# A change to a kernel

A Trainium2 kernel in Tile for eight cores. Each change is traced through the code before it is run; then its result is given, and at the end why.

## The inputs

From the reference program:

~~~python
D_MODEL = 1024
BATCH = 1
SEQ = 1024
DEPTH = 1
CHUNK = 64
D_MIX = D_MODEL
SB_HEADS = 8
SB_HEAD_DIM = 64
D_SB = SB_HEADS * SB_HEAD_DIM
CONV_GROUPS = 8
D_CONV = D_MIX - D_SB
CONV_WIDTH = 3
Q_BLOCK = 128
D_IN_PROJ = 3 * D_SB + 3 * D_CONV
PEER_HEADS = 8
N_KEYS = 128
N_EXPERTS = N_KEYS * N_KEYS
D_KEY = 256
D_HALF = D_KEY // 2
TOPK_HALF = 16
TOPK = 16
TOKEN_BLOCK = 128
EPS = 1e-6
kernel_name = "hymba_stickbreak_shortconv_peer_block"
_drawn_inputs = setup_float32
def setup_float32(seed: int = 0) -> dict:
    key = jax.random.key(0)
    ks = jax.random.split(key, 16)
    f32 = jnp.float32
    def gain(k, n):
        return (1.0 + 0.02 * jax.random.normal(k, (DEPTH, n))).astype(f32)
    return {
        "x": jax.random.normal(ks[0], (BATCH, SEQ, D_MODEL), f32),
        "norm1_g": gain(ks[1], D_MODEL),
        "w_in": jax.random.normal(ks[2], (DEPTH, D_MODEL, D_IN_PROJ), f32) * D_MODEL ** -0.5,
        "q_norm_g": gain(ks[3], SB_HEAD_DIM),
        "k_norm_g": gain(ks[4], SB_HEAD_DIM),
        "conv_w": jax.random.normal(ks[5], (DEPTH, CONV_WIDTH, D_CONV), f32) * CONV_WIDTH ** -0.5,
        "sb_out_g": gain(ks[6], D_SB),
        "conv_out_g": gain(ks[7], D_CONV),
        "w_out": jax.random.normal(ks[8], (DEPTH, D_MIX, D_MODEL), f32) * D_MIX ** -0.5,
        "norm2_g": gain(ks[9], D_MODEL),
        "peer_w_q": jax.random.normal(ks[10], (DEPTH, D_MODEL, PEER_HEADS * D_KEY), f32) * D_MODEL ** -0.5,
        "peer_sub_keys": jax.random.normal(ks[11], (DEPTH, 2, N_KEYS, D_HALF), f32) * D_HALF ** -0.5,
        "peer_u": jax.random.normal(ks[12], (DEPTH, N_EXPERTS, D_MODEL), f32) * D_MODEL ** -0.5,
        "peer_v": jax.random.normal(ks[13], (DEPTH, N_EXPERTS, D_MODEL), f32) * 0.5,
    }
def setup_float32(seed=0):
    import zlib
    import numpy as np
    out = dict(_drawn_inputs(seed))
    spreads = {}
    factors = {'q_norm_g': 11.161,
     'k_norm_g': 15.521,
     'conv_out_g': 2.81,
     'sb_out_g': 5.178,
     'norm2_g': 3.55}
    for name, (base, spread) in spreads.items():
        noise = np.random.default_rng([zlib.crc32(name.encode()), seed]).standard_normal(out[name].shape)
        drawn = base * np.exp(spread * noise) if base else spread * noise
        out[name] = __import__('jax').numpy.asarray(drawn.astype(out[name].dtype))
    for name, factor in factors.items():
        out[name] = (out[name] * factor).astype(out[name].dtype)
    return out
def setup_inputs():
    return {k: jnp.asarray(v).astype(jnp.bfloat16) for k, v in setup_float32(0).items()}
~~~

## The kernel

This version passes the check below.

~~~python
from concourse import mybir, bass
AF = mybir.ActivationFunctionType
OP = mybir.AluOpType
AX = mybir.AxisListType
BF = mybir.dt.bfloat16
F16 = mybir.dt.float16
F32 = mybir.dt.float32
I32 = mybir.dt.int32
GROUPS = [list(range(8))]
EPS = 1e-6
KB = 1024
NH = 2
TH = 512
TO = 64
BIG = 1.0e30
def input_shard_spec():
    cores = ("core_a", "core_b", "hbm")
    return {"peer_u": (None, cores, None), "peer_v": (None, cores, None)}
def kernel(tc, ins, outs):
    nc = tc.nc
    pid = nc.sync.partition_id()
    pida = nc.scalar.partition_id()
    x = ins["x"][0]
    out = outs[0][0]
    E = mybir.EngineType
    big_cm = tc.sbuf_pool(name="big", bufs=1)
    nrm_cm = tc.sbuf_pool(name="nrm", bufs=1)
    ps_cm = tc.psum_pool(name="ps", bufs=8)
    with big_cm as big, nrm_cm as nrm, ps_cm as psp:
        def bt(shape, dt, off, name):
            return big.tile(shape, dt, name=name, offset=off)
        turn = {}
        def rt(shape, dt, offs, name):
            turn[name] = turn.get(name, -1) + 1
            return bt(shape, dt, offs[turn[name] % len(offs)], name)
        def ps(shape=(128, 512), dt=F32, name="b", tag="b"):
            return psp.tile(list(shape), dt, name=name, tag=tag, bufs=3 if tag == "u" else 5)
        def bcast(dst, src, **kw):
            with tc.collective(replica_groups=GROUPS, shared_outs=[dst], sems=1) as cc:
                (r,) = cc.sems
                inc = cc.remote_dma_broadcast_einops(dst, src, remote_sem=r, **kw)
                cc.wait_inc(r, inc, acquire=[dst])
        g1t = nrm.tile([8, 128], BF, name="g1t")
        nc.scalar.dma_start(out=g1t[:], in_=ins["norm1_g"][0].rearrange("(a p) -> a p", p=128))
        xT = bt([128, 8, 1024], BF, 112 * KB, "xT")
        wraw = bt([128, 6, 8, 64], BF, 144 * KB, "wraw")
        wi = ins["w_in"][0].rearrange("(a p) (g c) -> p a g c", p=128, g=6)
        def load_x(n, d):
            nc.sync.dma_start_transpose(out=xT[:, d:d + 2, n * 512:(n + 1) * 512], in_=x[n * 512:(n + 1) * 512, d * 128:(d + 2) * 128])
        for i in range(6):
            nc.scalar.dma_start(out=wraw[:, i], in_=wi[:, :, i, bass.ds(pida * 64, 64)])
            if i < 4:
                load_x(0, 2 * i)
        pidp = nc.gpsimd.partition_id()
        gt = nrm.tile([31, 128], BF, name="gt")
        nc.vector.memset(gt[:], 0.0)
        nc.gpsimd.dma_start(out=gt[16:17, 0:64], in_=ins["q_norm_g"][:, :])
        nc.gpsimd.dma_start(out=gt[17:18, 0:64], in_=ins["k_norm_g"][:, :])
        nc.gpsimd.dma_start(out=gt[28:31, 0:64], in_=ins["conv_w"][0][:, bass.ds(pidp * 64, 64)])
        nc.gpsimd.dma_start(out=gt[0:8, :], in_=ins["norm2_g"][0].rearrange("(a p) -> a p", p=128))
        nc.gpsimd.dma_start(out=gt[8:16, 0:64], in_=ins["sb_out_g"][0].rearrange("(a p) -> a p", p=64))
        nc.gpsimd.dma_start(out=gt[8:16, 64:128], in_=ins["conv_out_g"][0].rearrange("(a p) -> a p", p=64))
        for d in range(0, 8, 2):
            load_x(1, d)
        UT = [bt([128, 8, 1024], BF, 16 * KB * e, f"UT{e}") for e in range(2)]
        def load_u(e, d):
            nc.sync.dma_start_transpose(out=UT[e][:, d:d + 2, :],
                                        in_=ins["peer_u"][0][e * 1024:(e + 1) * 1024, d * 128:(d + 2) * 128])
        wout = bt([128, 8, 1024], BF, 32 * KB, "wout")
        for d in range(0, 8, 2):
            load_u(0, d)
        kT = nrm.tile([128, 2, 128], BF, name="keysT")
        for j in range(2):
            nc.sync.dma_start_transpose(out=kT[:, j, :], in_=ins["peer_sub_keys"][0, j])
        for r in range(0, 8, 4):
            for half in range(2):
                nc.sync.dma_start(out=wout[half * 64:half * 64 + 64, r:r + 4],
                                  in_=ins["w_out"][0][half * 512 + r * 64:half * 512 + (r + 4) * 64, :].rearrange("(r p) d -> p r d", p=64))
        xoT = []
        for h in range(NH):
            t = bt([128, 8, TO], BF, (144 + h) * KB, f"xoT{h}")
            nc.sync.dma_start(out=t[:], in_=xT[:, :, bass.ds(pid * TO + h * TH, TO)])
            xoT.append(t)
        wq = nrm.tile([128, 8, 256], BF, name="wq")
        ones = nrm.tile([128, 128], BF, name="ones")
        nc.vector.memset(ones[:], 1.0)
        blk = nrm.tile([128, 128], BF, name="blk")
        nc.vector.memset(blk[:], 0.0)
        nc.vector.memset(blk[0:64, 0:64], 1.0)
        nc.vector.memset(blk[64:128, 64:128], 1.0)
        idb = nrm.tile([128, 128], BF, name="idb")
        nc.gpsimd.affine_select(out=idb[:], in_=ones[:], pattern=[[1, 128]], base=0,
                                channel_multiplier=-1, compare_op=OP.is_equal, fill=0.0)
        tri = nrm.tile([128, 128], BF, name="tri")
        nc.gpsimd.affine_select(out=tri[:], in_=ones[:], pattern=[[-1, 128]], base=0,
                                channel_multiplier=1, compare_op=OP.is_gt, fill=0.0)
        hid = nrm.tile([128, 128], BF, name="hid")
        nc.gpsimd.tensor_tensor(hid[:], tri[:], idb[:], op=OP.add)
        nc.gpsimd.tensor_scalar(hid[:], hid[:], -BIG, None, op0=OP.mult)
        idf = nrm.tile([128, 128], F32, name="idf")
        nc.gpsimd.tensor_copy(idf[:], idb[:])
        iot = nrm.tile([128, 128], I32, name="iot")
        nc.gpsimd.iota(iot[:], pattern=[[1, 128]], base=0, channel_multiplier=0)
        iotc = nrm.tile([128, 50], I32, name="iotc")
        segs = []
        off = 0
        for a in range(8):
            nb = 16 // (a + 1)
            segs.append((a, off, nb))
            nc.gpsimd.iota(iotc[:, off:off + nb], pattern=[[1, nb]], base=a * 16, channel_multiplier=0)
            off += nb
        nc.gpsimd.iota(iotc[:, off:off + 8], pattern=[[16, 8]], base=8 * 16, channel_multiplier=0)
        tail_off = off
        iotm = nrm.tile([128, 128, 16], BF, name="iotm")
        nc.gpsimd.tensor_copy(iotm[:], iot[:].unsqueeze(2).to_broadcast([128, 128, 16]))
        sel = nrm.tile([128, 4, 128], BF, name="sel")
        nc.gpsimd.memset(sel[:], 0.0)
        def fill_sel():
            nc.vector.tensor_reduce(out=sel[:, 0, 0:16], in_=idb[:].rearrange("p (r i) -> p i r", i=16), axis=AX.X, op=OP.max)
            for m in range(1, 4):
                nc.vector.tensor_copy(sel[:, m, 32 * m:32 * m + 16], sel[:, 0, 0:16])
        epsc = nrm.tile([128, 1], F32, name="epsc")
        nc.vector.memset(epsc[:], EPS)
        pre = nrm.tile([128, 1], F32, name="pre")
        nc.scalar.activation(pre[:], epsc[:], AF.Sqrt)
        warm = ps(name="warm", tag="u")
        N2 = [slice(0, 512), slice(512, 1024)]
        pj = [[ps(name=f"pj{g}{n}", tag="b" if n == 0 else "u") for n in range(2)] for g in range(3)]
        pcs = ps([128, 2, 4, 4], F32, name="pc")
        pc = [pcs[:, 0], pcs[:, 1]]
        wg = [bt([128, 8, 128], F16, (64 + 2 * g) * KB, f"wg{g}") for g in range(3)]
        sq = [bt([128, 1024], BF, (80 + 2 * d) * KB, f"sq{d}") for d in range(8)]
        g1c = nrm.tile([128, 8], F32, name="g1c")
        gc = nrm.tile([128, 31], F32, name="gc")
        gqk = nrm.tile([128, 1], F32, name="gqk")
        def project_one(n, d, g):
            nc.tensor.matmul(pj[g][n][:], wg[g][:, d, :], xT[:, d, N2[n]], start=(d == 0), stop=(d == 7))
        def project(n, d):
            for g in range(3):
                project_one(n, d, g)
        def column_squares(n):
            step = 2 - n
            for j in range(4):
                for d in range(step - 1, 8, step):
                    c = n * 512 + j * 128
                    nc.tensor.matmul(pc[n][:, j, 0:1], sq[d][:, c:c + 128], ones[:, 0:1], start=(d == step - 1), stop=(d == 7))
        def square_x(n, d):
            nc.vector.tensor_tensor(sq[d][:, N2[n]], xT[:, d, N2[n]], xT[:, d, N2[n]], op=OP.mult)
        def load_phase():
            for _ in range(6):
                nc.tensor.matmul(warm[:], ones[:], ones[:, 0:1].to_broadcast([128, 512]), start=True, stop=True)
            g1p = ps([128, 8], BF, "g1p", "b")
            nc.tensor.transpose(g1p[:], g1t[:], idb[0:8, 0:8])
            nc.vector.tensor_copy(g1c[:], g1p[:])
            for i in range(6):
                nc.vector.tensor_tensor(wg[i // 2][:, :, (i % 2) * 64:(i % 2) * 64 + 64], wraw[:, i],
                                        g1c[:].unsqueeze(2).to_broadcast([128, 8, 64]), op=OP.mult)
                if 1 <= i <= 4:
                    for d in (2 * i - 2, 2 * i - 1):
                        square_x(0, d)
                    nc.vector.tensor_tensor(sq[d][:, 0:512], sq[d][:, 0:512], sq[d - 1][:, 0:512], op=OP.add)
            for d in range(8):
                project_one(0, d, 0)
            column_squares(0)
        def gains():
            gp = ps([128, 31], BF, "gp")
            nc.tensor.transpose(gp[:], gt[:], idb[0:31, 0:31])
            nc.vector.tensor_copy(gc[:], gp[:])
            nc.vector.scalar_tensor_tensor(gqk[0:64], gc[0:64, 16:17], 8.0, gc[0:64, 17:18], op0=OP.mult, op1=OP.mult)
            nc.gpsimd.tensor_copy(gob[:], gc[:, 8:16].unsqueeze(2).to_broadcast([128, 8, TO]))
        def rsqrt(dst, xin, tmp):
            nc.vector.tensor_scalar(dst.bitcast(I32), xin.bitcast(I32), -0.5, float(0x5f3759df), op0=OP.mult, op1=OP.add)
            for _ in range(2):
                nc.vector.scalar_tensor_tensor(tmp, dst, -0.5, xin, op0=OP.mult, op1=OP.mult)
                nc.vector.tensor_tensor(tmp, tmp, dst, op=OP.mult)
                nc.vector.scalar_tensor_tensor(dst, tmp, 1.5, dst, op0=OP.add, op1=OP.mult)
        H = slice(64, 128)
        L = slice(0, 64)
        f = []
        for n in range(2):
            o4 = 48 * KB + 8 * KB * n
            f.append(dict(
                sqk=bt([128, 512], BF, (182 + n) * KB, f"sqk{n}"),
                rr=nrm.tile([128, 3, 4], F32, name=f"rr{n}"),
                rk=nrm.tile([128, 4], F32, name=f"rk{n}"),
                wide=bt([128, 4, 2, 64], F32, o4, f"wide{n}"),
                qf=bt([64, 512], F32, o4 + 2 * KB, f"qf{n}"),
                iv=bt([64, 512], F32, o4 + 4 * KB, f"iv{n}"),
                iv2=bt([64, 512], F32, o4 + 6 * KB, f"ivq{n}"),
                q=bt([64, 512], F16, (176 + n) * KB, f"qT{n}"),
                k=bt([64, 512], F16, (178 + n) * KB, f"kN{n}"),
                vx=bt([128, 512], BF, (180 + n) * KB, f"vx{n}"),
                bc=bt([128, 512], BF, (150 + n) * KB, f"bc{n}"),
                v=bt([128, 4, 64], BF, 72 * KB + 512 * n, f"vs{n}"),
                u0=bt([128, 512], F32, 160 * KB + 8 * KB * n, f"u0{n}"),
                u=bt([128, 514], F32, 162 * KB + 8 * KB * n, f"uu{n}"),
                y=bt([128, 512], F32, 164 * KB + 8 * KB * n + 512, f"y{n}"),
                mixed=bt([128, TH], BF, (73 + n) * KB, f"mixed{n}")))
        mixed = [f[n]["mixed"] for n in range(2)]
        def squares(n):
            t = f[n]
            nc.scalar.activation(t["sqk"][:], pj[0][n][:], AF.Square)
            for j in range(4):
                nc.tensor.matmul(pc[n][:, j, 1:3], t["sqk"][:, j * 128:(j + 1) * 128], blk[:, 0:128:64], start=True, stop=True)
        def evac_k(n):
            nc.vector.tensor_copy(f[n]["k"][:], pj[0][n][H])
        def evac_vbc(n):
            nc.scalar.copy(f[n]["vx"][:], pj[1][n][:])
            nc.scalar.copy(f[n]["bc"][:], pj[2][n][:])
            nc.gpsimd.tensor_tensor(f[n]["u0"][L], f[n]["vx"][H], f[n]["bc"][H], op=OP.mult)
        def evac_q(n):
            nc.scalar.activation(f[n]["qf"][:], pj[0][n][L], AF.Identity, scale=gqk[L])
        def norms(n):
            t = f[n]
            rr = t["rr"]
            rx = rr if n == 0 else nrm.tile([128, 3, 4], F32, name="rx")
            nc.vector.tensor_scalar(rx[:, 0], pc[n][:, :, 0], 1.0 / 1024, EPS, op0=OP.mult, op1=OP.add)
            for i in (1, 2):
                nc.vector.scalar_tensor_tensor(rx[:, i], rx[:, 0], 64 * EPS, pc[n][:, :, i], op0=OP.mult, op1=OP.add)
            if n == 0:
                nc.scalar.activation(rr[:], rr[:], AF.Sqrt)
                nc.vector.reciprocal(rr[:], rr[:])
                nc.scalar.activation(pre[:], epsc[:], AF.Softplus)
            else:
                rs = nrm.tile([128, 3, 4], F32, name="rs")
                rsqrt(rr[:], rx[:], rs[:])
            nc.vector.tensor_copy(t["wide"][:], rr[:, 0:2].rearrange("p i j -> p j i").unsqueeze(3).to_broadcast([128, 4, 2, 64]))
            nc.vector.tensor_scalar(t["rk"][:], rr[:, 2], -1.0, None, op0=OP.mult)
        def scaled(n):
            t = f[n]
            wide = t["wide"]
            row = ps(name="row")
            for j in range(4):
                nc.tensor.matmul(row[:, j * 128:(j + 1) * 128], wide[:, j].rearrange("p i c -> p (i c)"), idf[:], start=True, stop=True)
            nc.vector.tensor_tensor(t["q"][:], t["qf"][:], row[H], op=OP.mult)
            nc.scalar.copy(t["iv"][:], row[L])
            nc.scalar.activation(t["iv2"][:], row[L], AF.Square)
        def evac_v(n):
            t = f[n]
            vp = ps([128, 4, 64], BF, "vp")
            for j in range(4):
                nc.tensor.transpose(vp[:, j, :], t["vx"][L, j * 128:(j + 1) * 128], idb[0:64, 0:64])
            nc.vector.tensor_tensor(t["v"][:], vp[:], t["rr"][:, 0].unsqueeze(2).to_broadcast([128, 4, 64]), op=OP.mult)
        def conv_a(n):
            t = f[n]
            u = t["u"]
            nc.gpsimd.tensor_tensor(u[L, 2:514], t["u0"][L], t["iv2"][:], op=OP.mult)
            if n == 0:
                nc.gpsimd.memset(u[L, 0:2], 0.0)
            else:
                nc.gpsimd.tensor_copy(u[L, 0:2], f[0]["u"][L, 512:514])
            nc.gpsimd.tensor_scalar(t["y"][L], u[L, 2:514], gc[L, 30:31], None, op0=OP.mult)
            nc.gpsimd.tensor_tensor(t["u0"][L], t["bc"][L], t["iv"][:], op=OP.mult)
        def conv_tap(n, w):
            t = f[n]
            u, y = t["u"], t["y"]
            nc.vector.scalar_tensor_tensor(y[L], u[L, w:512 + w], gc[L, 28 + w:29 + w], y[L], op0=OP.mult, op1=OP.add)
        def conv_out(n):
            t = f[n]
            nc.vector.tensor_tensor(t["mixed"][H, :], t["y"][L], t["u0"][L], op=OP.mult)
        l2 = [bt([128, 512], F32, (96 + 2 * j) * KB, f"l2{j}") for j in range(8)]
        at = [dict(S=None, z={}, cols={}, a={}, o=None) for _ in range(2)]
        def att_z(q, j):
            A = at[q]
            c0 = max(0, 128 * j - 512 * q)
            N = 512 - c0
            A["cols"][j] = (c0, N)
            diag = j >= 4 * q
            z = ps(name="z")
            nc.tensor.matmul(z[:, :N], f[j // 4]["k"][:, (j % 4) * 128:(j % 4) * 128 + 128], f[q]["q"][:, c0:512],
                             start=True, stop=not diag)
            if diag:
                nc.tensor.matmul(z[:, 0:128], idb[:], hid[:], start=False, stop=True)
            A["z"][j] = z
        def att_step(q, j):
            A = at[q]
            c0, N = A["cols"][j]
            z, S = A["z"][j], A["S"]
            sp = rt([128, 512], F16, [128 * KB, 129 * KB, 75 * KB, 76 * KB], "sp")
            nc.scalar.activation(sp[:, c0:512], z[:, :N], AF.Softplus, scale=f[j // 4]["rr"][:, 2, j % 4:j % 4 + 1])
            nc.scalar.activation(l2[j][:, :N], z[:, :N], AF.Softplus, scale=f[j // 4]["rk"][:, j % 4:j % 4 + 1])
            C = ps(name="C")
            nc.tensor.matmul(C[:, :N], tri[:], sp[:, c0:512], start=True, stop=(S is None))
            if S is not None:
                c0p = A["c0p"]
                nc.tensor.matmul(C[:, c0p - c0:N], ones[:], S[:, c0p:512], start=False, stop=True)
            if j > 0:
                S2 = rt([128, 512], BF, [131 * KB, 132 * KB, 133 * KB], "S")
                if S is None:
                    nc.vector.tensor_copy(S2[:, c0:512], sp[:, c0:512])
                else:
                    if c0p > c0:
                        nc.vector.tensor_copy(S2[:, c0:c0p], sp[:, c0:c0p])
                    nc.vector.tensor_tensor(S2[:, c0p:512], sp[:, c0p:512], S[:, c0p:512], op=OP.add)
                A["S"] = S2
                A["c0p"] = c0
            nc.vector.tensor_tensor(l2[j][:, :N], l2[j][:, :N], C[:, :N], op=OP.add)
        def att_exp(q, j):
            A = at[q]
            c0, N = A["cols"][j]
            a = rt([128, 512], BF, [134 * KB, 135 * KB, 130 * KB, 77 * KB], "a")
            nc.scalar.activation(a[:, c0:512], l2[j][:, :N], AF.Exp, scale=-1.0)
            A["a"][j] = a
        def att_o(q, j):
            A = at[q]
            c0, N = A["cols"][j]
            if A["o"] is None:
                A["o"] = ps(name="o")
            nc.tensor.matmul(A["o"][0:64, c0:512], f[j // 4]["v"][:, j % 4, :], A["a"][j][:, c0:512], start=(j == 0), stop=(j == 4 * q + 3))
        def attend(q):
            nc.vector.tensor_copy(mixed[q][0:64, :], at[q]["o"][0:64, :])
        gob = nrm.tile([128, 8, TO], BF, name="gob")
        h2T = [bt([128, 8, 8, TO], BF, (64 + 8 * h) * KB, f"h2T{h}") for h in range(NH)]
        x1n = [bt([128, 1024], F32, (176 + 4 * h) * KB, f"x1n{h}") for h in range(NH)]
        x1q = bt([128, 8, 4, 32], F32, 184 * KB, "x1p")
        nc.gpsimd.memset(x1q[:], 0.0)
        x1p = [x1q, x1q]
        po = [{} for _ in range(NH)]
        def post_send(h):
            mr = bt([128, 8, TO], BF, 137 * KB, "mr")
            bcast(mr[:], mixed[h][:].rearrange("p (s t) -> p s t", s=8), rearrange="R p S t -> S p R t")
            po[h]["mr"] = mr
        def post_norm(h):
            mr = po[h]["mr"]
            msq = bt([128, 8, TO], BF, 138 * KB, "msq")
            nc.vector.tensor_tensor(msq[:], mr[:], mr[:], op=OP.mult)
            mp = ps(name="mp", tag="u" if h == 0 else "b")
            for r in range(8):
                nc.tensor.matmul(mp[:, :TO], blk[:], msq[:, r, :], start=(r == 0), stop=(r == 7))
            mg = bt([128, 8, TO], F16, 139 * KB, "mg")
            nc.vector.tensor_tensor(mg[:], mr[:], gob[:], op=OP.mult)
            mx = bt([128, TO], F32, 152 * KB, "mx")
            ms = bt([128, TO], F32, 152 * KB + 256, "ms")
            im = nrm.tile([128, TO], F32, name="im")
            nc.vector.tensor_scalar(mx[:], mp[:, :TO], 1.0 / 512, EPS, op0=OP.mult, op1=OP.add)
            rsqrt(im[:], mx[:], ms[:])
            mn = bt([128, 8, TO], F16, 136 * KB, "mn")
            nc.vector.tensor_tensor(mn[:], mg[:], im[:].unsqueeze(1).to_broadcast([128, 8, TO]), op=OP.mult)
            po[h]["mn"] = mn
        def post_out(h):
            mn = po[h]["mn"]
            xp = ps([128, 8, TO], F32, name="xp", tag="u" if h == 0 else "b")
            for d in range(8):
                for r in range(8):
                    nc.tensor.matmul(xp[:, d, :], wout[:, r, d * 128:(d + 1) * 128], mn[:, r, :], start=(r == 0), stop=(r == 7))
            po[h]["xp"] = xp
        def post_add(h):
            xp = po[h]["xp"]
            x1 = bt([128, 8, TO], F32, 140 * KB, "x1")
            xs = bt([128, 8, TO], BF, 142 * KB, "xs")
            for dd in (slice(0, 4), slice(4, 8)):
                nc.vector.tensor_tensor(x1[:, dd], xp[:, dd], xoT[h][:, dd], op=OP.add)
                nc.vector.tensor_tensor(xs[:, dd], x1[:, dd], x1[:, dd], op=OP.mult)
            np_ = ps(name="np", tag="u" if h == 0 else "b")
            for d in range(8):
                nc.tensor.matmul(np_[:, :TO], ones[:], xs[:, d, :], start=(d == 0), stop=(d == 7))
            xg = bt([128, 8, TO], F32, 112 * KB, "xg")
            nc.vector.tensor_tensor(xg[:], x1[:], gc[:, 0:8].unsqueeze(2).to_broadcast([128, 8, TO]), op=OP.mult)
            nx = bt([128, TO], F32, 152 * KB, "nx")
            ns = bt([128, TO], F32, 152 * KB + 256, "ns")
            iv2 = nrm.tile([128, TO], F32, name="iv2")
            nc.vector.tensor_scalar(nx[:], np_[:, :TO], 1.0 / 1024, EPS, op0=OP.mult, op1=OP.add)
            rsqrt(iv2[:], nx[:], ns[:])
            ho = bt([128, 8, TO], BF, 143 * KB, "ho")
            nc.vector.tensor_tensor(ho[:], xg[:], iv2[:].unsqueeze(1).to_broadcast([128, 8, TO]), op=OP.mult)
            nc.gpsimd.tensor_copy(x1p[h][:, :, :, 0:16], x1[:].rearrange("p d (m i) -> p d m i", m=4))
            bcast(h2T[h][:], ho[:], repeat="R p a t -> S p R a t")
        def x1_natural(h):
            for n in range(2):
                xt = ps([128, 4, 128], F32, name="xt")
                for d in range(4):
                    nc.tensor.transpose(xt[:, d, :], x1p[h][:, n * 4 + d].rearrange("p m i -> p (m i)"), idf[:])
                nc.scalar.copy(x1n[h][:, N2[n]], xt[:].rearrange("p a b -> p (a b)"))
        prs = [None] * NH
        def router(h):
            qT = bt([128, 2, 512], F16, 144 * KB, "qT")
            enc = bt([128, 4, 2, 128], I32, 146 * KB, "enc")
            cand = bt([128, 4, 50], F32, 150 * KB, "cand")
            ra = bt([128, 4, 16, 16], BF, 151 * KB, "ra")
            rb = bt([128, 4, 16, 16], F32, 153 * KB, "rb")
            tmp = bt([128, 2, 128], F32, 157 * KB, "tmp")
            for m in range(2):
                qp = ps(name="qp")
                for d in range(8):
                    nc.tensor.matmul(qp[:], wq[:, d, m * 128:(m + 1) * 128], h2T[h][:, :, d, :], start=(d == 0), stop=(d == 7))
                nc.scalar.copy(qT[:, m, :], qp[:])
            vv = nrm.tile([128, 4, 2, 16], F32, name="vv")
            for t in range(4):
                spx = ps([128, 2, 128], F32, "spx")
                for j in range(2):
                    nc.tensor.matmul(spx[:, j, :], qT[:, j, t * 128:(t + 1) * 128], kT[:, j, :], start=True, stop=True)
                nc.vector.scalar_tensor_tensor(enc[:, t], spx[:].bitcast(I32), -128,
                                               iot[:].unsqueeze(1).to_broadcast([128, 2, 128]),
                                               op0=OP.bitwise_and, op1=OP.bitwise_or)
                for j in range(2):
                    ev = enc[:, t, j, :].bitcast(F32)
                    nc.vector.max(vv[:, t, j, 0:8], ev)
                    nc.vector.match_replace(tmp[:, j, :], vv[:, t, j, 0:8], ev, -3.0e38)
                    nc.vector.max(vv[:, t, j, 8:16], tmp[:, j, :])
            ii = nrm.tile([128, 4, 2, 16], I32, name="ii")
            nc.vector.tensor_scalar(ii[:], vv[:].bitcast(I32), 127, None, op0=OP.bitwise_and)
            ib = nrm.tile([128, 4, 2, 16], BF, name="ib")
            nc.vector.tensor_copy(ib[:], ii[:])
            for a, o, nb in segs:
                nc.vector.tensor_tensor(cand[:, :, o:o + nb], vv[:, :, 0, a:a + 1].to_broadcast([128, 4, nb]),
                                        vv[:, :, 1, 0:nb], op=OP.add)
            nc.vector.tensor_tensor(cand[:, :, tail_off:tail_off + 8], vv[:, :, 0, 8:16],
                                    vv[:, :, 1, 0:1].to_broadcast([128, 4, 8]), op=OP.add)
            ci = cand[:].bitcast(I32)
            nc.vector.scalar_tensor_tensor(ci, ci, -256, iotc[:].unsqueeze(1).to_broadcast([128, 4, 50]),
                                           op0=OP.bitwise_and, op1=OP.bitwise_or)
            top = nrm.tile([128, 4, 16], F32, name="top")
            for t in range(4):
                nc.vector.max(top[:, t, 0:8], cand[:, t, :])
                nc.vector.match_replace(tmp[:, 0, 0:50], top[:, t, 0:8], cand[:, t, :], -3.0e38)
                nc.vector.max(top[:, t, 8:16], tmp[:, 0, 0:50])
            pk = nrm.tile([128, 3, 4, 16], F32, name="pk")
            pos = nrm.tile([128, 4, 16], I32, name="pos")
            posb = nrm.tile([128, 4, 16], BF, name="posb")
            for j in range(2):
                if j == 0:
                    nc.vector.tensor_scalar(pos[:], top[:].bitcast(I32), 240, 4, op0=OP.bitwise_and, op1=OP.logical_shift_right)
                else:
                    nc.vector.tensor_scalar(pos[:], top[:].bitcast(I32), 15, None, op0=OP.bitwise_and)
                nc.vector.tensor_copy(posb[:], pos[:])
                for t in range(4):
                    nc.vector.tensor_tensor(ra[:, t], posb[:, t].unsqueeze(1).to_broadcast([128, 16, 16]),
                                            iotm[:, 0:16, :], op=OP.is_equal)
                    nc.vector.tensor_tensor(rb[:, t], ra[:, t], ib[:, t, j, :].unsqueeze(2).to_broadcast([128, 16, 16]), op=OP.mult)
                    nc.vector.tensor_reduce(out=pk[:, j, t, :], in_=rb[:, t].rearrange("p a k -> p k a"), axis=AX.X, op=OP.add)
            ex = nrm.tile([128, 4, 16], F32, name="ex")
            sm = nrm.tile([128, 4], F32, name="sm")
            nc.vector.tensor_tensor(ex[:], top[:], top[:, :, 0:1].to_broadcast([128, 4, 16]), op=OP.subtract)
            nc.scalar.activation(ex[:], ex[:], AF.Exp)
            nc.vector.tensor_reduce(out=sm[:], in_=ex[:], axis=AX.X, op=OP.add)
            nc.vector.reciprocal(sm[:], sm[:])
            nc.vector.tensor_tensor(pk[:, 2], ex[:], sm[:].unsqueeze(2).to_broadcast([128, 4, 16]), op=OP.mult)
            pkb = nrm.tile([128, 3, 4, 16], BF, name="pkb")
            nc.vector.tensor_copy(pkb[:], pk[:])
            pr = bt([16, 8, 3, TO], BF, 146 * KB, "prsend")
            for j in range(3):
                pp = ps([16, 512], BF, "pp")
                for t in range(4):
                    nc.tensor.transpose(pp[:, t * 128:(t + 1) * 128], pkb[:, j, t, :], idb[:])
                nc.scalar.copy(pr[:, :, j, :], pp[:].rearrange("k (s t) -> k s t", s=8))
            pb = nrm.tile([128, 3, TO], BF, name="pb", bufs=2)
            bcast(pb[:], pr[:], rearrange="R k S j t -> S (R k) j t")
            return pb
        Gr = [bt([128, 8, 16, TO], BF, (128 + 16 * h) * KB, f"Gr{h}") for h in range(NH)]
        def gates(h, pb):
            Gs = bt([128, 8, 16, TO], BF, 112 * KB, "Gs")
            gv = Gs[:].rearrange("p c i t -> p t (c i)")
            for c in range(TO // 16):
                ts = slice(c * 16, c * 16 + 16)
                A = bt([128, 128, 16], BF, (160 + 8 * (c % 2)) * KB, "ohA")
                B = bt([128, 128, 16], BF, (164 + 8 * (c % 2)) * KB, "ohB")
                nc.vector.tensor_tensor(A[:], iotm[:], pb[:, 0, ts].unsqueeze(1).to_broadcast([128, 128, 16]), op=OP.is_equal)
                nc.vector.tensor_tensor(B[:], iotm[:], pb[:, 1, ts].unsqueeze(1).to_broadcast([128, 128, 16]), op=OP.is_equal)
                nc.vector.tensor_tensor(B[:], B[:], pb[:, 2, ts].unsqueeze(1).to_broadcast([128, 128, 16]), op=OP.mult)
                for t4 in range(4):
                    g = ps([128, 4, 128], F32, "g")
                    for i in range(4):
                        t = t4 * 4 + i
                        nc.tensor.matmul(g[:, i, :], B[:, :, t], A[:, :, t], start=True, stop=True)
                    nc.scalar.copy(gv[:, c * 16 + t4 * 4:c * 16 + t4 * 4 + 4, :], g[:])
            bcast(Gr[h][:], Gs[:], rearrange="R p S i t -> S p R i t")
        W = [[bt([128, TH], BF, (80 + 16 * h + i) * KB, f"W{h}_{i}") for i in range(16)] for h in range(NH)]
        def up(h):
            for i in range(16):
                u = ps(name="u", tag="u")
                for d in range(8):
                    nc.tensor.matmul(u[:], UT[i // 8][:, d, (i % 8) * 128:(i % 8 + 1) * 128],
                                     h2T[h][:, :, d, :].rearrange("p r (m t) -> p m r t", t=16), start=(d == 0), stop=(d == 7))
                nc.scalar.activation(W[h][i][:], u[:], AF.Gelu)
        def weigh(h):
            for i in range(16):
                wv = W[h][i][:].rearrange("p (m r t) -> p m r t", m=4, r=8)
                nc.vector.tensor_tensor(wv, wv, Gr[h][:, :, i, :].rearrange("p r (m t) -> p m r t", t=16), op=OP.mult)
        def part_tile(h, m):
            return bt([128, 1024], BF, (64 + 2 * m) * KB, f"part{h}{m}")
        def down(h, m, V, part):
            for n in range(2):
                yp = ps(name=f"yp{n}", tag="u")
                for i in range(16):
                    nc.tensor.matmul(yp[:], W[h][i][:, m * 128:(m + 1) * 128], V[i // 4][:, i % 4, N2[n]],
                                     start=(i == 0), stop=(i == 15))
                if n == 0:
                    nc.scalar.copy(part[:, N2[n]], yp[:])
                else:
                    nc.vector.tensor_copy(part[:, N2[n]], yp[:])
        def total(h, m, rcv, fin):
            q = slice(32 * m, 32 * m + 16)
            for n in range(2):
                fp = ps(name="fp")
                nc.tensor.matmul(fp[:], sel[:, m, :], rcv[:, N2[n]], start=True, stop=True)
                nc.vector.tensor_tensor(fin[q, N2[n]], fp[q, :], x1n[h][q, N2[n]], op=OP.add)
        def store(h, m, fall):
            q = slice(32 * m, 32 * m + 16)
            nc.sync.dma_start(out=out[h * TH:(h + 1) * TH, :].rearrange("(r k p) d -> p k r d", p=16, k=4)[:, m], in_=fall[q])
        with tc.manual_schedule(engines={E.Activation, E.DVE, E.PE, E.Pool}):
            load_phase()
            for d in range(8):
                project_one(0, d, 1)
            squares(0)
            for d in range(8):
                project_one(0, d, 2)
            evac_k(0)
            norms(0)
            evac_vbc(0)
            gains()
            evac_q(0)
            scaled(0)
            evac_v(0)
            conv_a(0)
            for d in range(3):
                project(1, d)
                square_x(1, d)
            for j in (3, 2, 1, 0):
                att_z(0, j)
            for j in (3, 2, 1, 0):
                att_step(0, j)
                if j:
                    project(1, 6 - j)
                    square_x(1, 6 - j)
                if j == 1:
                    for d in (6, 7):
                        project(1, d)
                        square_x(1, d)
                    column_squares(1)
                    conv_tap(0, 1)
            conv_tap(0, 0)
            conv_out(0)
            squares(1)
            for j in (3, 2, 1, 0):
                att_exp(0, j)
            norms(1)
            for j in (0, 1, 2, 3):
                att_o(0, j)
            attend(0)
            evac_q(1)
            evac_k(1)
            evac_vbc(1)
            post_send(0)
            for d in range(0, 8, 2):
                load_u(1, d)
            scaled(1)
            evac_v(1)
            for j in (7, 6, 5, 4):
                att_z(1, j)
            att_step(1, 7)
            post_norm(0)
            att_step(1, 6)
            post_out(0)
            att_step(1, 5)
            att_step(1, 4)
            post_add(0)
        nc.sync.dma_start(out=wq[:], in_=ins["peer_w_q"][0].rearrange("(a p) c -> p a c", p=128)[:, :, bass.ds(pid * 256, 256)])
        with tc.manual_schedule(engines={E.Activation}):
            for j in (3, 2, 1, 0):
                att_z(1, j)
            for j in (3, 2, 1, 0):
                att_step(1, j)
            conv_a(1)
            for j in range(8):
                att_exp(1, j)
                att_o(1, j)
            conv_tap(1, 1)
            conv_tap(1, 0)
            conv_out(1)
            attend(1)
        x1_natural(0)
        post_send(1)
        post_norm(1)
        post_out(1)
        post_add(1)
        x1_natural(1)
        V = [bt([128, 4, 1024], BF, (32 + 8 * q) * KB, f"V{q}") for q in range(4)]
        vsrc = ins["peer_v"][0].rearrange("(g p) d -> p g d", p=128)
        for q in range(16):
            nc.sync.dma_start(out=V[q // 4][:, q % 4], in_=vsrc[:, q])
        fill_sel()
        pb0 = router(0)
        gates(0, pb0)
        up(0)
        pb1 = router(1)
        gates(1, pb1)
        up(1)
        weigh(0)
        weigh(1)
        part0 = bt([128, 4, 1024], BF, 64 * KB, "part0")
        rcv0 = bt([128, 4, 1024], BF, 72 * KB, "rcv0")
        for m in range(4):
            down(0, m, V, part0[:, m])
        bcast(rcv0[:], part0[:], rearrange="R (S i) m d -> S (R i) m d")
        fin0 = bt([128, 1024], BF, 16 * KB, "fin0")
        fall0 = bt([128, 8, 1024], BF, 0, "fall0")
        parts = [bt([128, 1024], BF, (18 + 2 * m) * KB, f"part1{m}") for m in range(4)]
        rcvs = [bt([128, 1024], BF, (112 + 2 * m) * KB, f"rcv1{m}") for m in range(4)]
        fins = [bt([128, 1024], BF, (120 + 2 * m) * KB, f"fin1{m}") for m in range(4)]
        fall1 = bt([128, 8, 1024], BF, 144 * KB, "fall1")
        def finish(m):
            q = slice(32 * m, 32 * m + 16)
            total(1, m, rcvs[m], fins[m])
            bcast(fall1[q], fins[m][q], repeat="R p d -> S p R d")
            store(1, m, fall1)
        for m in range(4):
            down(1, m, V, parts[m])
            bcast(rcvs[m][:], parts[m][:], rearrange="R (S i) d -> S (R i) d")
            if m == 0:
                for n in range(2):
                    fp = ps(name="fp")
                    for k in range(4):
                        nc.tensor.matmul(fp[:], sel[:, k, :], rcv0[:, k, N2[n]], start=(k == 0), stop=(k == 3))
                    nc.vector.tensor_tensor(fin0[:, N2[n]], fp[:], x1n[0][:, N2[n]], op=OP.add)
                bcast(fall0[:], fin0[:], repeat="R p d -> S p R d")
                for k in range(4):
                    store(0, k, fall0)
            else:
                finish(m - 1)
        finish(3)
~~~

## The check

Each version is built for the chip and then run in the instruction-level simulator with its race detector on. The run must end, and the outputs must be finite and agree with the reference within bounds. A version can fail by a data race, a semaphore race, a deadlock, NaN or inf, wrong values, a read of memory that it has not written, or a refusal by the build. The simulator fills memory that was never written with NaN and refuses most reads of bytes that still belong to an earlier tile. Tile gives a tile its slot at its first write; tiles of one tag take their slots in the order in which the code first writes them, while other ready work may be reordered; a deadlock over slots is found when the kernel is built.

## Change 1, to the kernel above

~~~diff
--- before.py
+++ after.py
@@ -139,13 +139,13 @@
             for g in range(3):
                 project_one(n, d, g)
         def column_squares(n):
-            step = 2 - n
+            ds = (1, 3, 5, 6, 7) if n == 0 else range(8)
             for j in range(4):
-                for d in range(step - 1, 8, step):
+                for d in ds:
                     c = n * 512 + j * 128
-                    nc.tensor.matmul(pc[n][:, j, 0:1], sq[d][:, c:c + 128], ones[:, 0:1], start=(d == step - 1), stop=(d == 7))
-        def square_x(n, d):
-            nc.vector.tensor_tensor(sq[d][:, N2[n]], xT[:, d, N2[n]], xT[:, d, N2[n]], op=OP.mult)
+                    nc.tensor.matmul(pc[n][:, j, 0:1], sq[d][:, c:c + 128], ones[:, 0:1], start=(d == ds[0]), stop=(d == 7))
+        def square_x(n, d, eng=None):
+            (eng or nc.vector).tensor_tensor(sq[d][:, N2[n]], xT[:, d, N2[n]], xT[:, d, N2[n]], op=OP.mult)
         def load_phase():
             for _ in range(6):
                 nc.tensor.matmul(warm[:], ones[:], ones[:, 0:1].to_broadcast([128, 512]), start=True, stop=True)
@@ -155,13 +155,14 @@
             for i in range(6):
                 nc.vector.tensor_tensor(wg[i // 2][:, :, (i % 2) * 64:(i % 2) * 64 + 64], wraw[:, i],
                                         g1c[:].unsqueeze(2).to_broadcast([128, 8, 64]), op=OP.mult)
-                if 1 <= i <= 4:
+                if 1 <= i <= 3:
                     for d in (2 * i - 2, 2 * i - 1):
                         square_x(0, d)
                     nc.vector.tensor_tensor(sq[d][:, 0:512], sq[d][:, 0:512], sq[d - 1][:, 0:512], op=OP.add)
             for d in range(8):
                 project_one(0, d, 0)
-            column_squares(0)
+            for d in (6, 7):
+                nc.scalar.activation(sq[d][:, N2[0]], xT[:, d, N2[0]], AF.Square)
         def gains():
             gp = ps([128, 31], BF, "gp")
             nc.tensor.transpose(gp[:], gt[:], idb[0:31, 0:31])
@@ -200,13 +201,17 @@
         def squares(n):
             t = f[n]
             nc.scalar.activation(t["sqk"][:], pj[0][n][:], AF.Square)
+        def pc_squares(n):
+            t = f[n]
             for j in range(4):
                 nc.tensor.matmul(pc[n][:, j, 1:3], t["sqk"][:, j * 128:(j + 1) * 128], blk[:, 0:128:64], start=True, stop=True)
         def evac_k(n):
             nc.vector.tensor_copy(f[n]["k"][:], pj[0][n][H])
-        def evac_vbc(n):
+        def evac_x(n):
             nc.scalar.copy(f[n]["vx"][:], pj[1][n][:])
+        def evac_b(n):
             nc.scalar.copy(f[n]["bc"][:], pj[2][n][:])
+            nc.scalar.activation(f[n]["iv2"][:], f[n]["iv"][:], AF.Square)
             nc.gpsimd.tensor_tensor(f[n]["u0"][L], f[n]["vx"][H], f[n]["bc"][H], op=OP.mult)
         def evac_q(n):
             nc.scalar.activation(f[n]["qf"][:], pj[0][n][L], AF.Identity, scale=gqk[L])
@@ -233,8 +238,10 @@
             for j in range(4):
                 nc.tensor.matmul(row[:, j * 128:(j + 1) * 128], wide[:, j].rearrange("p i c -> p (i c)"), idf[:], start=True, stop=True)
             nc.vector.tensor_tensor(t["q"][:], t["qf"][:], row[H], op=OP.mult)
-            nc.scalar.copy(t["iv"][:], row[L])
-            nc.scalar.activation(t["iv2"][:], row[L], AF.Square)
+            t["row"] = row
+        def scaled_iv(n):
+            t = f[n]
+            nc.scalar.copy(t["iv"][:], t["row"][L])
         def evac_v(n):
             t = f[n]
             vp = ps([128, 4, 64], BF, "vp")
@@ -497,65 +504,74 @@
         def store(h, m, fall):
             q = slice(32 * m, 32 * m + 16)
             nc.sync.dma_start(out=out[h * TH:(h + 1) * TH, :].rearrange("(r k p) d -> p k r d", p=16, k=4)[:, m], in_=fall[q])
-        with tc.manual_schedule(engines={E.Activation, E.DVE, E.PE, E.Pool}):
+        with tc.manual_schedule(engines={E.Activation, E.DVE, E.PE, E.Pool, E.SP}):
             load_phase()
             for d in range(8):
+                square_x(1, d, nc.gpsimd)
+            squares(0)
+            gains()
+            column_squares(0)
+            pc_squares(0)
+            evac_q(0)
+            norms(0)
+            evac_k(0)
+            for d in range(8):
                 project_one(0, d, 1)
-            squares(0)
+            evac_x(0)
+            scaled(0)
+            scaled_iv(0)
+            evac_v(0)
+            for j in (3, 2, 1):
+                att_z(0, j)
             for d in range(8):
                 project_one(0, d, 2)
-            evac_k(0)
-            norms(0)
-            evac_vbc(0)
-            gains()
-            evac_q(0)
-            scaled(0)
-            evac_v(0)
+            att_step(0, 3)
+            evac_b(0)
+            att_z(0, 0)
+            project(1, 0)
+            att_step(0, 2)
             conv_a(0)
-            for d in range(3):
+            project(1, 1)
+            project(1, 2)
+            att_step(0, 1)
+            project(1, 3)
+            project(1, 4)
+            att_step(0, 0)
+            for d in (5, 6, 7):
                 project(1, d)
-                square_x(1, d)
-            for j in (3, 2, 1, 0):
-                att_z(0, j)
-            for j in (3, 2, 1, 0):
-                att_step(0, j)
-                if j:
-                    project(1, 6 - j)
-                    square_x(1, 6 - j)
-                if j == 1:
-                    for d in (6, 7):
-                        project(1, d)
-                        square_x(1, d)
-                    column_squares(1)
-                    conv_tap(0, 1)
+            squares(1)
+            column_squares(1)
+            conv_tap(0, 1)
             conv_tap(0, 0)
-            conv_out(0)
-            squares(1)
             for j in (3, 2, 1, 0):
                 att_exp(0, j)
-            norms(1)
+            conv_out(0)
             for j in (0, 1, 2, 3):
                 att_o(0, j)
+            pc_squares(1)
             attend(0)
             evac_q(1)
-            evac_k(1)
-            evac_vbc(1)
             post_send(0)
             for d in range(0, 8, 2):
                 load_u(1, d)
+            norms(1)
+            evac_k(1)
+            evac_x(1)
             scaled(1)
+            scaled_iv(1)
             evac_v(1)
             for j in (7, 6, 5, 4):
                 att_z(1, j)
+            post_norm(0)
             att_step(1, 7)
-            post_norm(0)
             att_step(1, 6)
             post_out(0)
             att_step(1, 5)
             att_step(1, 4)
             post_add(0)
-        nc.sync.dma_start(out=wq[:], in_=ins["peer_w_q"][0].rearrange("(a p) c -> p a c", p=128)[:, :, bass.ds(pid * 256, 256)])
-        with tc.manual_schedule(engines={E.Activation}):
+            nc.sync.dma_start(out=wq[:], in_=ins["peer_w_q"][0].rearrange("(a p) c -> p a c", p=128)[:, :, bass.ds(pid * 256, 256)])
+        with tc.manual_schedule(engines={E.Activation, E.DVE, E.Pool}):
+            evac_b(1)
             for j in (3, 2, 1, 0):
                 att_z(1, j)
             for j in (3, 2, 1, 0):
@@ -576,8 +592,9 @@
         x1_natural(1)
         V = [bt([128, 4, 1024], BF, (32 + 8 * q) * KB, f"V{q}") for q in range(4)]
         vsrc = ins["peer_v"][0].rearrange("(g p) d -> p g d", p=128)
-        for q in range(16):
-            nc.sync.dma_start(out=V[q // 4][:, q % 4], in_=vsrc[:, q])
+        with tc.manual_schedule(engines={E.SP}):
+            for q in range(16):
+                nc.sync.dma_start(out=V[q // 4][:, q % 4], in_=vsrc[:, q])
         fill_sel()
         pb0 = router(0)
         gates(0, pb0)
~~~

### Trace

1. The hunks, in order.
- `column_squares`: sums `sq` over d in (1, 3, 5, 6, 7) for n=0 and 0..7 for n=1; PSUM tile `pcs`. `square_x` takes an engine.
- `load_phase`: DVE squares d 0..5; ACT squares d 6, 7; `column_squares(0)` leaves.
- `squares` splits off `pc_squares`; `evac_vbc` splits into `evac_x` and `evac_b`; `iv2` is now squared from SBUF `iv`.
- `scaled` keeps `row` in the dict; `scaled_iv` copies it.
- The first manual block gains SP and a new order; the n=1 squares go to Pool; the `wq` load moves inside.
- The second block gains DVE and Pool and starts with `evac_b(1)`.
- The `V` loads get a manual SP block.

2. Is each x square counted once? For i=1, d=0,1 are squared and sq[1] += sq[0]. For i=2, sq[3] += sq[2]; for i=3, sq[5] += sq[4]. ACT writes sq[6] and sq[7] alone. The set (1, 3, 5, 6, 7) therefore covers eight blocks. For n=1, Pool writes columns 512..1023 of all eight and `range(8)` reads all. `ds[0]` is 1 or 0, and d=7 stops both. The sums are complete.

3. Do accumulation flags in `pcs` clash? The Trainium skill's PSUM page says that `first_mm` clears bits of a whole bank by quadrants, not data. `column_squares(0)` runs j=0 through d=1,3,5,6,7 before j=1 starts, so no group is open at the next start. `pc_squares` uses single start-and-stop matmuls after that. For n=1, `column_squares(1)` finishes before `pc_squares(1)`, with only other banks written between. `norms(0)` follows both n=0 parts and `norms(1)` follows both n=1 parts. Column 3 of each group is unwritten and also unread.

4. Are the new operands legal? Pool multiplies bf16 `xT` by itself into `sq`, all SBUF. ACT squares bf16 SBUF, and fp32 SBUF `iv` into `iv2`, both [64, 512] on partitions 0..63. Pool touches no PSUM: `u0` is built from `vx` and `bc` in SBUF. Square needs no new constant. These lines are legal.

5. Who writes `iv` before `evac_b` reads it? `scaled_iv(0)` precedes `evac_b(0)`, with `scaled(0)` setting `t["row"]` earlier. `scaled_iv(1)` is in block one and `evac_b(1)` opens block two. `conv_a(0)` and `conv_a(1)` read `iv2` later than both. `gqk` is written in `gains()`, before `evac_q(0)`; `gc` also precedes the taps. `gob` is a closure name, assigned before the block runs. All first reads have a writer.

6. Does tag "b" (five slots) run out on the new PE order? g1p is freed by the DVE copy. pj00 and gp come next, and gp is freed in `gains`. Then pcs: live {pj00, pcs}. `evac_q` on ACT and `evac_k` on DVE free pj00; both stand before pj10. pj10 is freed by `evac_x`. row is freed by DVE's q multiply and ACT's `scaled_iv`; vp by DVE. Then z3, z2, z1: live {pcs, z3, z2, z1}. pj20 makes five.

7. Can C for j=3 then be placed? The two Softplus reads on ACT precede it in code and free z3: live {pcs, z2, z1, pj20, C}, five. C's DVE add depends on nothing later. `att_z(0, 0)` takes a slot freed by C or by ACT's `bc` copy of pj20; that copy stands in `evac_b(0)` before it. Live is {pcs, z2, z1, z0} and C for j=2 fits, after z2 is freed. At the end only pcs remains, then o. The order closes without a cycle.

8. For q=1: pcs ends in `norms(1)`, row and vp end before the z tiles need them. z7, z6, z5, z4 plus one C is five, and each step frees its z before the next C. In block two z3..z0 plus C is five again. No wait points to a later instruction.

9. Tag "u" (three slots): warm is finished, pj01, pj11, pj21 fill it. `evac_q(1)` and `evac_k(1)` free pj01, `evac_x(1)` frees pj11. pj21 now lives until `evac_b(1)` in block two. That leaves two slots for mp, xp and np in `post_norm(0)`, `post_out(0)`, `post_add(0)`. mp and xp take them; np reuses mp's slot, as DVE reads mp in `post_norm`. A held third slot therefore does not stop PE, and later "u" tiles start after ACT's copy.

10. Do fixed SBUF offsets collide with the longer lives? vx1 sits at 181 KB and `x1n1` covers 180..184 KB, but `x1_natural(1)` comes after block two. bc1 is 151..152 KB, mx starts at 152 KB. u01 is at 168 KB, below x1n0 at 176. iv0 and iv1 at 52 and 60 KB are overwritten only by `V`, traced after `conv_a(1)`. xg at 112 KB needs `xT` done: projections and Pool squares are all earlier. wg at 64..70 KB is done before h2T0 arrives in `post_add(0)`.

11. Can SP in fixed order hang? In code order SP has `xoT`, `load_u(1)`, then `wq`. `xoT` waits for `wraw`'s readers in `load_phase`. `post_send(0)` needs `attend(0)` and `conv_out(0)`, both earlier. `V` waits for `wout` in `post_out(1)`, which does not need `V`. DVE now sits in `post_norm(0)` before `att_step(1, 7)` until mr arrives, but every core sends mr's source before that point. The broadcast's internal engines and semaphores are not printed; their printed order has no cycle.

12. Does the Pool order starve anything? Squares, gob, u0, `conv_a(0)` run in that order; squares depend only on `xT`. `conv_tap(0, 1)` waits for y from `conv_a(0)`, and that depends only on ACT's `iv2` and `bc`. Pool's half of `sq` (512..1023) is disjoint from the DVE/ACT half, and Tile orders PE's reads.

13. Every traced place closes. The riskiest access is the pj21 tile held across blocks with tag "u"; `evac_b(1)` first in block two frees it, while mp's read by DVE frees np's slot. Residual risk is in SP ordering against unprinted collective waits. The forecast is a pass.

Verdict before the run: it passes the check (chance of passing: 80 in 100).

### Result

The version passed the check.

## Why change 1 passed

A near version deadlocked:

~~~text
concourse.bass_interp.DeadlockException: Deadlock detected!
Tile pj20_194 (needed by I-409, InstMatmult from kernel.py::137) is waiting for a slot of tag 'b' of pool 'ps' (bufs=5); all of that tag's slots are held by pc_196, row_385, z_400, z_403, z_406.
Tile V0_992 (needed by I-998, InstDMACopy from kernel.py::596) is waiting for a slot of tag 'offset=32768 bytes=8192 bufs=1 align_bytes=32' of pool 'big' (bufs=1); live tiles on the bytes of that tag's free slots: wout_137.
If the tiles on a line above must be live at the same time, raise bufs= for their tag or give some of them another tag.
[cut]
~~~

From that version to this one:

~~~diff
--- before.py
+++ after.py
@@ -212,4 +212,5 @@
         def evac_b(n):
             nc.scalar.copy(f[n]["bc"][:], pj[2][n][:])
+            nc.scalar.activation(f[n]["iv2"][:], f[n]["iv"][:], AF.Square)
             nc.gpsimd.tensor_tensor(f[n]["u0"][L], f[n]["vx"][H], f[n]["bc"][H], op=OP.mult)
         def evac_q(n):
@@ -242,5 +243,4 @@
             t = f[n]
             nc.scalar.copy(t["iv"][:], t["row"][L])
-            nc.scalar.activation(t["iv2"][:], t["iv"][:], AF.Square)
         def evac_v(n):
             t = f[n]
@@ -520,6 +520,7 @@
             evac_x(0)
             scaled(0)
+            scaled_iv(0)
             evac_v(0)
-            for j in (3, 2, 1, 0):
+            for j in (3, 2, 1):
                 att_z(0, j)
             for d in range(8):
@@ -527,7 +528,7 @@
             att_step(0, 3)
             evac_b(0)
+            att_z(0, 0)
             project(1, 0)
             att_step(0, 2)
-            scaled_iv(0)
             conv_a(0)
             project(1, 1)
@@ -558,4 +559,5 @@
             evac_x(1)
             scaled(1)
+            scaled_iv(1)
             evac_v(1)
             for j in (7, 6, 5, 4):
@@ -571,5 +573,4 @@
         with tc.manual_schedule(engines={E.Activation, E.DVE, E.Pool}):
             evac_b(1)
-            scaled_iv(1)
             for j in (3, 2, 1, 0):
                 att_z(1, j)
~~~

The place where it could most easily have broken is tag `b`, which has five slots. In this version the live set before `project_one(0, d, 2)` is `pc`, `z` for j=3, 2, 1: four tiles, because `scaled_iv(0)` already stands before it and its `nc.scalar.copy(t["iv"][:], t["row"][L])` is the last read of `row`. `pj20` takes the fifth slot. `att_z(0, 0)` comes after `evac_b(0)`, whose ACT copy is the last read of `pj20`.

The near version had both the other way. `for j in (3, 2, 1, 0)` put four tiles before the third projection, and `scaled_iv(0)` stood after `att_step(0, 2)`. Its message lists the holders of `b` as `pc_196, row_385, z_400, z_403, z_406`, three z tiles with `row`, while `pj20_194` waits; the fourth z tile, for j=3, had already been freed by the Softplus reads in `att_step(0, 3)`. ACT's order is fixed, so the `row` copy and the reads of the next z tile in `att_step(0, 2)` come after `evac_b(0)`, which reads `pj20`, and that closes the cycle. The line on `V0_992` and `wout_137` is likely a consequence: `wout` is read in `post_out`, which is never reached.

The rule comes from the message and the code: a slot is freed only after its tile's last use, here its last reader, and a manually ordered engine cannot run that reader early. Moving the `iv2` square into `evac_b` keeps it after `iv` and before `conv_a`.

On a chip. No chip run of this version is shown, and a pass in the simulator leaves that open.

The trace in hindsight. Steps 6 and 7 decided it: they count pcs plus three z tiles plus pj20 as five, with row freed by `scaled_iv`, and place z0 after the `bc` copy; the near version's holders are five as well, with `row` in the slot that `pj20` takes here.

Step 6 is right in "pj20 makes five": with `row` still live, `pj20` would have had to wait for another tile to be freed. Step 3 is right that only other banks are written between `column_squares(1)` and `pc_squares(1)`: the matmuls between them are those of `att_o`, into the tile `o`.

Step 12 is too narrow in "depends only on ACT's `iv2` and `bc`": `conv_a(0)` also reads `iv`, `gc` and, through `u0`, `vx`; all of them are written earlier, so its conclusion holds. Step 11 rested partly on unprinted broadcast internals; the pass settles that doubt, and the hold of `pj21` in step 9, for the simulator.

To carry over. When engines are put in manual order and a PSUM tile's reader is split off, count the tag's live tiles at each new first write, and where they fill the tag's slots, check that the last reader of at least one held tile does not stand behind work that needs the new tile.
